# A change to a kernel

A Trainium2 kernel in Tile. Each change is traced through the code before it is run; then its result is given, and at the end why.

## The inputs

From the reference program:

~~~python
D_MODEL = 1024
BATCH = 1
SEQ = 512
DEPTH = 1
HEAD_DIM = 128
HEADS_PER_GROUP = 4
ATTN_GROUPS = ((128, 1), (512, 4), (2048, 16))
N_ATTN_GROUPS = len(ATTN_GROUPS)
ATTN_HEADS = HEADS_PER_GROUP * N_ATTN_GROUPS
ATTN_QK_WIDTH = ATTN_HEADS * HEAD_DIM
ATTN_OUT_WIDTH = HEADS_PER_GROUP * HEAD_DIM
BLOCK = 128
ROPE_THETA = 500000.0
ROPE_DIM = HEAD_DIM // 4
SSM_WIDTH = 512
SSM_GROUP = 16
SSM_GROUPS = SSM_WIDTH // SSM_GROUP
SSM_STATE = 64
DT_MIN = 0.001
DT_MAX = 0.1
D_FF = -(-8 * D_MODEL // (3 * 256)) * 256
PLE_DIM = 256
EPS = 1e-6
IN_WIDTH = 3 * ATTN_QK_WIDTH + SSM_WIDTH + 2 * D_MODEL
kernel_name = "hybrid_dilated_attn_s5_gated_block"
~~~

The reference program's inputs, by name, type and shape:

~~~text
x: float32 [1, 512, 1024]
p: float32 [1, 1, 512, 256]
positions: int32 [1, 512]
g_mix: float32 [1, 1024]
w_in: float32 [1, 1024, 7168]
a_re: float32 [1, 32, 64]
a_im: float32 [1, 32, 64]
log_dt: float32 [1, 32]
b_re: float32 [1, 32, 64, 16]
b_im: float32 [1, 32, 64, 16]
c_re: float32 [1, 32, 16, 64]
c_im: float32 [1, 32, 16, 64]
d_skip: float32 [1, 32, 16]
w_attn_proj: float32 [1, 512, 1024]
w_glu_a: float32 [1, 512, 1024]
w_glu_b: float32 [1, 512, 1024]
w_out: float32 [1, 1024, 1024]
g_ffn: float32 [1, 1024]
w_ffn_gate: float32 [1, 1024, 2816]
w_ffn_up: float32 [1, 1024, 2816]
w_ffn_down: float32 [1, 2816, 1024]
w_ple_gate: float32 [1, 1024, 1024]
w_ple_proj: float32 [1, 256, 1024]
g_final: float32 [1024]
~~~

## The kernel

This version passes the check below. Parts that the changes do not touch are left out, as marked.

~~~python
import math
from contextlib import ExitStack
import numpy as np
import concourse.bass as bass
import concourse.tile as tile
from concourse import mybir
from concourse._compat import with_exitstack
F32 = mybir.dt.float32
F32R = mybir.dt.float32r
I32 = mybir.dt.int32
AF = mybir.ActivationFunctionType
ALU = mybir.AluOpType
# ... lines 13 to 18 left out
NG = 3
# ... lines 20 to 31 left out
SLOT = 1024
C_ID, C_M0, C_M2, C_E, C_INV, C_SGN, C_N = 0, 128, 512, 640, 656, 657, 658
def make_consts():
    c = np.zeros((P, C_N), np.float32)
    c[:, C_ID:C_ID + P] = np.eye(P)
    j = np.arange(P)
    cur = np.where(j[None, :] >= j[:, None], 0.0, NEG)
    prev = np.where(j[None, :] <= j[:, None], 0.0, NEG)
    c[:, C_M0:C_M0 + 384] = np.concatenate([cur, prev, cur], axis=1)
    causal = j[None, :] >= j[:, None]
    c[:, C_M2:C_M2 + P] = np.where(causal & ((j[None, :] - j[:, None]) % 4 == 0), 0.0, NEG)
    c[:32, C_E:C_E + 16] = np.tile(np.eye(16), (2, 1))
    inv = (500000.0 ** (-np.arange(16) * 2.0 / 32.0)).astype(np.float32)
    c[:32, C_INV] = np.tile(inv, 2)
    c[:16, C_SGN] = -1.0
    c[16:32, C_SGN] = 1.0
    return c
def _two_pi_parts():
    rest = 2.0 * math.pi
    parts = []
    for bits in (10, 23):
        q = math.floor(rest * 2.0**bits) / 2.0**bits
        parts.append(q)
        rest -= q
    parts.append(float(np.float32(rest)))
    return parts
TWO_PI = _two_pi_parts()
@with_exitstack
def kernel_body(
    ctx: ExitStack, tc: tile.TileContext,
    x, p, positions, g_mix, w_in, a_re, a_im, log_dt, b_re, b_im, c_re, c_im, d_skip,
    w_attn_proj, w_glu_a, w_glu_b, w_out, g_ffn, w_ffn_gate, w_ffn_up, w_ffn_down,
    w_ple_gate, w_ple_proj, g_final, consts, out,
):
# ... lines 66 to 87 stand in the diff
    w_ple_gate, w_ple_proj = w_ple_gate[0], w_ple_proj[0]
    out = out[0]
    x_r = x.rearrange("(r i) d -> r i d", r=4)
    p_r = p.rearrange("(r i) d -> r i d", r=4)
    out_r = out.rearrange("(r i) d -> r i d", r=4)
    cpool = ctx.enter_context(tc.tile_pool(name="cpool", bufs=1))
    wpool = ctx.enter_context(tc.tile_pool(name="wpool", bufs=1))
    psum = ctx.enter_context(tc.tile_pool(name="psum", bufs=1, space=bass.MemoryType.PSUM))
    dram = ctx.enter_context(tc.tile_pool(name="dram", bufs=1, space=bass.MemoryType.DRAM))
    apool = ctx.enter_context(tc.tile_pool(name="apool", bufs=1))
    uid = [0]
    def nm(s):
        uid[0] += 1
        return f"{s}_{uid[0]}"
    def mm_ps():
        return psum.tile([P, 512], F32, tag="mm", name=nm("mm"), bufs=4)
    def aux_ps():
        return psum.tile([P, 512], F32, tag="aux", name=nm("aux"), bufs=4)
    chunks = []
    keys = []
    RAW_BUFS, HL_BUFS = 4, 3
    class Weights:
        def __init__(self):
            self.raw = {}
            self.hl = {}
            self.nd = 0
            self.ns = 0
            self.np = 0
        def dma(self):
            i = self.nd
            if i >= len(chunks):
                return
            self.nd += 1
            _, nk, n = chunks[i].shape
            t = wpool.tile([P, SLOT], F32, tag="raw", name=nm("raw"), bufs=RAW_BUFS)
            v = t[:, :nk * n].rearrange("p (k n) -> p k n", n=n)
            nc.sync.dma_start(v, chunks[i])
            self.raw[i] = t
        def split(self):
            i = self.ns
            self.ns += 1
            while self.nd <= i:
                self.dma()
            _, nk, n = chunks[i].shape
            sz = nk * n
# ... lines 133 to 138 left out
            while self.nd < min(i + 1 + RAW_BUFS, len(chunks)):
                self.dma()
        def get(self, key):
            i = self.np
            self.np += 1
            assert keys[i] == key, (keys[i], key)
            self.ahead(1)
            return self.hl.pop(i)
        def ahead(self, n):
            while self.ns < min(self.np + n, len(chunks)):
                self.split()
    ws = Weights()
    def wsrc(w, r0, nk, c0, n):
        return w[r0:r0 + nk * P, c0:c0 + n].rearrange("(k p) n -> p k n", p=P)
    def add(key, w, r0, nk, c0, n):
        keys.append(key)
        chunks.append(wsrc(w, r0, nk, c0, n))
    def add_qk(h):
        for g in range(NG):
            for o in (0, QKW):
                add("qk", w_in, 0, KD, o + (g * NH + h) * HD, HD)
    def add_v(hp, g):
        for k in range(2):
            add("v", w_in, k * 512, 4, 2 * QKW + g * 512 + hp * 256, 256)
    add_v(0, 0)
    for m in range(4):
        add("u", w_in, 0, KD, O_U + P * m, P)
    add_v(0, 1)
    add_v(0, 2)
    add_qk(0)
    add_qk(1)
    add_qk(2)
    for g in range(NG):
        add_v(1, g)
    add_qk(3)
    for mp in range(4):
        for key, o in (("ga", O_GA), ("gs", O_GS)):
            for m in (2 * mp, 2 * mp + 1):
                add(key, w_in, 0, KD, o + P * m, P)
    for mp in range(4):
        for w in (w_attn_proj, w_glu_b, w_glu_a):
            add("mg", w, 0, 4, 256 * mp, 256)
    for m in range(KD):
        add("wo", w_out, 0, KD, P * m, P)
    HF = DFF // 2
    NF = HF // P
    for hf in range(2):
        for f in range(NF):
            for w in (w_ffn_gate, w_ffn_up):
                add("gu", w, 0, KD, hf * HF + f * P, P)
        if hf == 1:
            for c in range(2):
                add("pp", w_ple_proj, 0, 2, 512 * c, 512)
        for m in range(KD):
            add("dn", w_ffn_down, hf * HF, 6, m * P, P)
            add("dn", w_ffn_down, hf * HF + 6 * P, NF - 6, m * P, P)
    for c in range(4):
        for k in range(2):
            add("pg", w_ple_gate, k * 512, 4, 256 * c, 256)
    get = ws.get
# ... lines 199 to 223 stand in the diff
    def gemm(ps, w, c0, act, start=True, stop=True, k0=0):
        wh, wl = w
        ah, al = act
        nk = wh.shape[1]
        for k in range(nk):
            mm3(ps, wh[:, k, c0:c0 + P], wl[:, k, c0:c0 + P], ah[:, k0 + k, :], al[:, k0 + k, :],
# ... lines 230 to 236 stand in the diff
    ones = cpool.tile([P, P], F32, name="ones")
    dve.memset(ones, 1.0)
    halfpi = cpool.tile([P, 1], F32, name="halfpi")
    pool.memset(halfpi, math.pi / 2)
    gmix = cpool.tile([P, KD], F32, name="gmix")
    gffn = cpool.tile([P, KD], F32, name="gffn")
    cosT = cpool.tile([32, T], F32, name="cosT")
    sinT = cpool.tile([32, T], F32, name="sinT")
    warm = psum.tile([P, 512], F32, tag="mm", name="warm", bufs=4)
    for i in range(8):
        nc.tensor.matmul(warm[:, 0:P], lhsT=ones, rhs=ones, start=True, stop=True)
    rs_nat = cpool.tile([P, 4], F32, name="rs_nat")
    rs_res = cpool.tile([P, 4], F32, name="rs_res")
    rs_bc = cpool.tile([P, T], F32, name="rs_bc")
    xn = apool.tile([P, 2, KD, T], F32R, tag="A", name="xn")
    xn_hi, xn_lo = xn[:, 0], xn[:, 1]
    xT_d = dram.tile([D, T], F32, name="xT_d")
    def rsqrt_dve(r, v, t, it):
        V = dve
        V.tensor_scalar(it, v.bitcast(I32), 1, None, op0=ALU.logical_shift_right)
        V.tensor_scalar(r.bitcast(I32), it, -1.0, 1597463007.0, op0=ALU.mult, op1=ALU.add)
        for _ in range(3):
            if v.shape[1] == 1:
                V.scalar_tensor_tensor(t, r, v, r, op0=ALU.mult, op1=ALU.mult)
            else:
                V.tensor_mul(t, r, r)
                V.tensor_mul(t, t, v)
            V.tensor_scalar(t, t, -0.5, 1.5, op0=ALU.mult, op1=ALU.add)
            V.tensor_mul(r, r, t)
    def res(ap):
        return ap.rearrange("p (r i) -> p r i", r=4)
    def nat(ap):
        return ap.rearrange("p (i r) -> p r i", r=4)
    mix = ExitStack()
# ... lines 271 to 278 left out
    par = gate_tile()[:, 0:384].rearrange("p (n g) -> p n g", g=16)
    sb_ = gate_tile()
    ain = sb_[0:16, 0:384].rearrange("q (a n) -> q a n", a=3)
# ... lines 282 to 284 left out
    with tc.tile_pool(name="xpool", bufs=1) as xpool:
# ... lines 286 to 294 left out
        while ws.nd < RAW_BUFS:
# ... lines 296 to 298 left out
        pool.dma_start(ain[:, 0, :], a_re[0].rearrange("(gp g2) p -> gp (g2 p)", g2=2))
        pool.dma_start(ain[:, 1, :], a_im[0].rearrange("(gp g2) p -> gp (g2 p)", g2=2))
# ... lines 301 to 308 left out
        st = xpool.tile([P, 3, 4], F32, name="xstat")
# ... lines 310 to 338 left out
        def square(r):
            junk = xpool.tile([P, D], F32, tag="junk", name=nm("junk"), bufs=1)
            sca.activation(junk, xts[r], AF.Square, accum_out=st[:, 0, r:r + 1])
        wv0 = []
        def v_tile(r):
            if r % 2 == 0:
                pv0.append(mm_ps())
            if not wv0:
                wv0.extend([get("v"), get("v")])
# ... lines 348 to 358 left out
        high(1)
        v_tile(0)
        low(1)
        keep(0)
        turn(2)
        high(2)
        v_tile(1)
        low(2)
        keep(1)
        turn(3)
        high(3)
        v_tile(2)
        low(3)
        ws.ahead(2)
        square(0)
        square(1)
        keep(2)
        v_tile(3)
        square(2)
        square(3)
        keep(3)
        pu = [mm_ps(), mm_ps()]
        gemm(pu[0], get("u"), 0, (xn_hi, xn_lo))
        dve.tensor_scalar(st[:, 1], st[:, 0], 1.0 / D, EPS, op0=ALU.mult, op1=ALU.add)
        rsqrt_dve(rs_nat, st[:, 1], st[:, 2], st_i)
        gemm(pu[1], get("u"), 0, (xn_hi, xn_lo))
        ps = aux_ps()
        for r in range(4):
            mmf(ps[:, r * P:(r + 1) * P], rs_nat[:, r:r + 1].to_broadcast([P, P]), ident)
        sca.copy(rs_bc, ps)
    def reduce_angle(eng, ang, t, n, nh, r, half=False):
        eng.tensor_scalar(t, ang, 1.0 / (2 * math.pi), MAGIC, op0=ALU.mult, op1=ALU.add)
        eng.tensor_scalar(n, t, -MAGIC, None, op0=ALU.add)
# ... lines 392 to 404 stand in the diff
    us = dram.tile([SSMW, 8, 64], F32, name="us")
    kscr = [dram.tile([32, 4, 240], F32, name=f"ks{i}") for i in range(4)]
    yscr = [dram.tile([P, 8, 64], F32, name=f"ys{i}") for i in range(4)]
    u2 = L3b.tile([P, 32, 64], F32, name="u2")
    pw = L3b.tile([P, 2, 16, 9], F32, name="pw")
    pwrev = L3b.tile([P, 2, 16, 8], F32, name="pwrev")
    qj = L3b.tile([P, 2, 16, 9], F32, name="qj")
    Bb = L3b.tile([P, 2, 16, 16], F32, name="Bb")
    bblk = L3b.tile([P, 2, 4, 2, 16], F32, name="bblk")
    CT = L3b.tile([P, 2, 16, 16], F32, name="CT")
    dT = L3b.tile([32, 16], F32, name="dT")
    Hp = L3b.tile([P, 2, 4, 2, 64], F32, name="Hp")
    kp = L3b.tile([32, 4, 240], F32, name="kp")
    def sb(shape, tag, bufs=1):
        return L3b.tile(shape, F32, tag=tag, name=nm(tag), bufs=bufs)
    def rotary_tables():
        V = dve
        ang, at, an, anh = (x[0:32, i] for x in (sb([P, 2, T], "qk", 4), sb([P, 2, T], "qk", 4))
                            for i in range(2))
# ... lines 424 to 437 stand in the diff
        pt = sc[:, 256:320].rearrange("p (g c) -> p g c", c=4)
        pool.memset(bblk, 0.0)
        pool.memset(Hp, 0.0)
# ... lines 441 to 447 stand in the diff
        transpose(ps[0:32, 48:64], din, 16)
        nxt = [0]
        def new():
            nxt[0] += 1
            return par[:, nxt[0] - 1, :]
        lr, li, ld = new(), new(), new()
        dve.tensor_copy(par[:, 0:3, :], ps[:, 0:48].rearrange("p (a g) -> p a g", a=3))
        dve.tensor_copy(dT, ps[0:32, 48:64])
        for i in range(2):
            psc = aux_ps()
            for q in range(4):
                mmf(psc[:, q * P:(q + 1) * P], cst_in[i][:, q].rearrange("p a b -> p (a b)"), ident)
            v = psc.rearrange("p (q j c) -> p q j c", j=2, c=16)
# ... lines 461 to 467 stand in the diff
        V.tensor_scalar(t, ld, 1.0 / math.log(2.0), MAGIC, op0=ALU.mult, op1=ALU.add)
        V.tensor_scalar(k, t, -MAGIC, None, op0=ALU.add)
        ln2_hi = 0.693145751953125
        V.scalar_tensor_tensor(r, k, -ln2_hi, ld, op0=ALU.mult, op1=ALU.add)
        V.scalar_tensor_tensor(r, k, -(math.log(2.0) - ln2_hi), r, op0=ALU.mult, op1=ALU.add)
        V.tensor_scalar(e, r, 1.0 / 5040, 1.0 / 720, op0=ALU.mult, op1=ALU.add)
        for c in (120, 24, 6, 2, 1, 1):
# ... lines 475 to 481 stand in the diff
        fi = L3b.tile([P, 2, 16], I32, name="fi")
        for i, kk in enumerate((k1, k)):
            V.tensor_scalar(f1, kk, 127.0, 8388608.0, op0=ALU.add, op1=ALU.mult)
# ... lines 485 to 491 stand in the diff
        V.tensor_scalar(t, t, 1.0 / 256, None, op0=ALU.mult)
        V.tensor_scalar(em, t, 1.0 / 9, 1.0, op0=ALU.mult, op1=ALU.add)
        for c in (8, 7, 6, 5, 4, 3, 2):
# ... lines 495 to 507 stand in the diff
        sn, cs = new(), new()
# ... lines 509 to 515 stand in the diff
        V.tensor_scalar(cm1, cm1, -2.0, None, op0=ALU.mult)
        V.tensor_scalar(mag, em, 1.0, None, op0=ALU.add)
        V.tensor_mul(nr, em, cm1)
# ... lines 519 to 525 stand in the diff
        V.tensor_copy(pw[:, 1, :, 1], ni)
        den, zr, zi = new(), f1, e
        V.tensor_mul(den, lr, lr)
        V.tensor_mul(t, li, li)
        V.tensor_add(den, den, t)
        V.reciprocal(den, den)
        V.tensor_mul(zr, nr, lr)
        V.tensor_mul(t, ni, li)
        V.tensor_add(zr, zr, t)
        V.tensor_mul(zr, zr, den)
        V.tensor_mul(zi, ni, lr)
# ... lines 537 to 543 stand in the diff
        G.tensor_mul(Bb[:, 0], bst[:, 0], zrb)
        G.tensor_mul(bt, bst[:, 1], zib)
        G.tensor_sub(Bb[:, 0], Bb[:, 0], bt)
# ... lines 547 to 553 stand in the diff
                br = tab[:, 0, :, b:b + 1].to_broadcast([P, 16, a])
                bi = tab[:, 1, :, b:b + 1].to_broadcast([P, 16, a])
                dr, di = tab[:, 0, :, 1 + b:1 + b + a], tab[:, 1, :, 1 + b:1 + b + a]
                tt = pt[:, :, :a]
                V.tensor_mul(dr, src_r, br)
                V.tensor_mul(tt, src_i, bi)
                V.tensor_sub(dr, dr, tt)
# ... lines 561 to 576 stand in the diff
        Bp = sb([P, 2, 4, 8, 16], "Bp", 2)
        sh = [P, 4, 8, 16]
        prr = pwrev[:, 0, gs, :].unsqueeze(3).to_broadcast(sh)
        pri = pwrev[:, 1, gs, :].unsqueeze(3).to_broadcast(sh)
        br = Bb[:, 0, gs, :].unsqueeze(2).to_broadcast(sh)
        bi = Bb[:, 1, gs, :].unsqueeze(2).to_broadcast(sh)
        tb = sb([P, 4, 8, 16], "tb")
# ... lines 584 to 601 stand in the diff
            for g in range(4):
                mmf(ps[:, g * P:(g + 1) * P], BpT[:, i, g],
                    u2[:, 8 * q + 2 * g:8 * q + 2 * g + 2, :].rearrange("p a k -> p (a k)"))
            pv = ps.rearrange("p (g a k) -> p g a k", g=4, a=2)
            for g2 in range(2):
# ... lines 607 to 613 stand in the diff
        Cp = sb([P, 2, 4, 9, 16], "Cp", 2)
        front[q][1] = Cp
        tb = sb([P, 4, 9, 16], "tc")
        sh = [P, 4, 9, 16]
        pcr = pw[:, 0, gs, :].unsqueeze(3).to_broadcast(sh)
        pci = pw[:, 1, gs, :].unsqueeze(3).to_broadcast(sh)
        cr = CT[:, 0, gs, :].unsqueeze(2).to_broadcast(sh)
        ci = CT[:, 1, gs, :].unsqueeze(2).to_broadcast(sh)
        G.tensor_mul(Cp[:, 0], pcr, cr)
        G.tensor_mul(tb, pci, ci)
        G.tensor_sub(Cp[:, 0], Cp[:, 0], tb)
        yield G.lag(-4)
        G.tensor_mul(Cp[:, 1], pci, cr)
        G.tensor_mul(tb, pcr, ci)
        G.tensor_add(Cp[:, 1], Cp[:, 1], tb)
        G.tensor_scalar(Cp[:, 1], Cp[:, 1], -1.0, None, op0=ALU.mult)
        for i in range(2):
# ... lines 631 to 637 stand in the diff
                mmf(ps[0:32, g * P:(g + 1) * P], bblk[:, i, g].rearrange("p a c -> p (a c)"),
                    Cp[:, i, g, 0:8, :].rearrange("p d c -> p (d c)"), i == 0, i == 1)
        sca.copy(kp[:, :, 112:240], ps[0:32].rearrange("p (g n) -> p g n", g=4))
        dd = sb([32, 4, 16], "dd")
# ... lines 642 to 652 stand in the diff
                    toep[16 * s:16 * s + 16, :, g2, :],
                    kscr[q][16 * g2:16 * g2 + 16, :, (7 - s) * 16:(7 - s) * 16 + P])
        yield 4
    def ssm_states(q):
        G = pool
        gs = slice(4 * q, 4 * q + 4)
        w = front[q][0]
        wv = w.rearrange("p a g (K j) -> p a g K j", j=8)
        L = sb([P, 3, 4, 8, 8], "Lst")
        S = sb([P, 3, 4, 8], "Sst")
        W8 = sb([P, 2, 4, 8], "W8")
        ta = sb([P, 2, 4, 8], "ta")
        tb2 = sb([P, 2, 4, 8], "tb2")
        sh8 = [P, 2, 4, 8]
        G.memset(L[:, :, :, :, 0], 0.0)
        G.memset(S[:, :, :, 0], 0.0)
        G.tensor_copy(L[:, 1:3, :, :, 1], wv[:, :, :, :, 0])
        G.tensor_scalar(L[:, 0, :, :, 1], wv[:, 1, :, :, 0], -1.0, None, op0=ALU.mult)
        l8r = pw[:, 0, gs, 8].unsqueeze(1).unsqueeze(3).to_broadcast(sh8)
        l8i = pw[:, 1, gs, 8].unsqueeze(1).unsqueeze(3).to_broadcast(sh8)
        for j in range(1, 8):
            G.tensor_mul(ta, L[:, 1:3, :, :, j], l8r)
            G.tensor_mul(tb2, L[:, 0:2, :, :, j], l8i)
            G.tensor_add(ta, ta, tb2)
            if j < 7:
                G.tensor_add(L[:, 1:3, :, :, j + 1], ta, wv[:, :, :, :, j])
# ... lines 679 to 684 stand in the diff
        l64i = qj[:, 1, gs, 8].unsqueeze(1).to_broadcast(sh1)
        G.tensor_copy(S[:, 1:3, :, 1], W8[:, :, :, 0])
        G.tensor_scalar(S[:, 0, :, 1], W8[:, 1, :, 0], -1.0, None, op0=ALU.mult)
        for K in range(1, 7):
            G.tensor_mul(ta[:, :, :, 0], S[:, 1:3, :, K], l64r)
            G.tensor_mul(tb2[:, :, :, 0], S[:, 0:2, :, K], l64i)
            G.tensor_add(ta[:, :, :, 0], ta[:, :, :, 0], tb2[:, :, :, 0])
            G.tensor_add(S[:, 1:3, :, K + 1], ta[:, :, :, 0], W8[:, :, :, K])
            G.tensor_scalar(S[:, 0, :, K + 1], S[:, 2, :, K + 1], -1.0, None, op0=ALU.mult)
            yield G.lag(-4)
        shf = [P, 4, 8, 8]
        qr = qj[:, 0, gs, 0:8].unsqueeze(2).to_broadcast(shf)
        qi = qj[:, 1, gs, 0:8].unsqueeze(2).to_broadcast(shf)
        ft = sb(shf, "ft")
        for i in range(2):
            s1 = S[:, 1 + i].unsqueeze(3).to_broadcast(shf)
            s0 = S[:, i].unsqueeze(3).to_broadcast(shf)
            G.tensor_mul(ft, s1, qr)
            G.tensor_add(L[:, 1 + i], L[:, 1 + i], ft)
            G.tensor_mul(ft, s0, qi)
            for g2 in range(2):
                sl = slice(64 * g2, 64 * g2 + 64)
# ... lines 707 to 715 stand in the diff
            o = ps[:, g * P:(g + 1) * P]
            for i in range(2):
                mmf(o, Cp[:, i, g, 1:9, :].rearrange("p d c -> p (d c)"),
                    Hp[:, i, g].rearrange("p a k -> p (a k)"), i == 0, False)
# ... lines 720 to 725 stand in the diff
        yield 3
        for g in range(8):
            nc.sync.dma_start(yF[16 * g:16 * g + 16, q, :].rearrange("c (s k) -> c s k", s=8),
                              yscr[q].rearrange("(s c) g k -> g c s k", c=16)[g])
        yield 1
    def together(*gens):
        live = [[pe_now[0], g] for g in gens]
        while live:
            for item in list(live):
                if item[0] <= pe_now[0]:
                    try:
                        item[0] = pe_now[0] + next(item[1])
                    except StopIteration:
                        live.remove(item)
            if live:
                yield max(0.0, min(i[0] for i in live) - pe_now[0])
    def ssm_main():
        yield from ssm_prep()
        yield from together(ssm_inputs(0), ssm_outputs(0))
        for q in range(4):
            if q < 3:
                yield from together(ssm_states(q), ssm_inputs(q + 1))
                yield from together(ssm_y(q), ssm_outputs(q + 1))
            else:
                yield from ssm_states(q)
                yield from ssm_y(q)
    qk = {}
    vt = {}
# ... lines 754 to 759 stand in the diff
            n = 256 if b < 3 else 128
            dst = pa if b < 2 else pb
            mmf(dst[:, (b % 2) * 256:(b % 2) * 256 + n], q0[:, 1, b * P:(b + 1) * P],
                q0[:, 0, b * P:b * P + n])
        m0 = cst[:, C_M0:C_M0 + 256]
        for b in range(4):
            n = 256 if b < 3 else 128
# ... lines 767 to 773 stand in the diff
                sl = slice(r * P, (r + 1) * P)
                mmf(ps[:, sl], qq[:, 1, sl], qq[:, 0, sl])
            for r in range(4):
                c0 = 896 + 512 * g + P * r
# ... lines 778 to 784 stand in the diff
        g1 = st[:, 896:1408]
        g2 = st[:, 1408:1920]
        def comb(E, dst, op):
            d3 = dst[:, 0:384].rearrange("p (b c) -> p b c", c=P)
            E.tensor_tensor(nat(dst), res(g1), res(g2), op=op)
            E.tensor_tensor(d3, d3, curA, op=op)
            E.tensor_tensor(dst[:, 384:512], dst[:, 384:512], cur4[3], op=op)
            d3 = dst[:, P:512].rearrange("p (b c) -> p b c", c=P)
# ... lines 793 to 805 stand in the diff
        m3 = mb[:, 0:384].rearrange("p (b c) -> p b c", c=P)
# ... lines 807 to 824 stand in the diff
            sl = slice(b * P, (b + 1) * P)
            mmf(o0[:, sl], v0[:, b, hc], cur4[b], True, b == 0)
            if b:
                mmf(o0[:, sl], v0[:, b - 1, hc], st[:, 256 * (b - 1) + P:256 * b], False, True)
        sca.copy(attnF[:, h], o0)
        o1 = aux_ps()
        for r in range(4):
            sl = slice(r * P, (r + 1) * P)
# ... lines 833 to 844 stand in the diff
        dve.stream_shuffle(sh, a, swap16)
        if g > 0:
            dve.tensor_mul(res(sh), res(sh), nat(sinT))
            dve.tensor_mul(res(a), res(a), nat(cosT))
        else:
            dve.tensor_mul(sh, sh, sinT)
            dve.tensor_mul(a, a, cosT)
# ... lines 852 to 857 stand in the diff
                gemm(ps, get("qk"), 0, (xn_hi, xn_lo))
                if i == 0:
                    if g > 0:
                        dve.tensor_mul(res(t[:, i]), nat(ps), nat(rs_bc))
                    else:
                        dve.tensor_mul(t[:, i], ps, rs_bc)
                elif g > 0:
                    sca.copy(res(t[:, i]), nat(ps))
                else:
                    sca.copy(t[:, i], ps)
                rotary(t[0:32, i], g)
                tick()
            qk[h, g] = t
    def v_evac(t, pv, g, b):
# ... lines 872 to 877 stand in the diff
            wh, wl = get("v")
            for b in range(4):
                o = pv[b // 2][:, (b % 2) * 256:(b % 2) * 256 + 256]
                for kk in range(4):
                    k = 4 * kh + kk
                    if g > 0:
                        ah, al = (nat(xx[:, k, :])[:, b] for xx in (xn_hi, xn_lo))
                    else:
                        ah, al = (xx[:, k, b * P:(b + 1) * P] for xx in (xn_hi, xn_lo))
                    mm3(o, ah, al, wh[:, kk, :], wl[:, kk, :], kh == 0 and b % 2 == 0 and kk == 0,
                        kh == 1 and b % 2 == 1 and kk == 3)
                if b == 1:
                    ws.ahead(2)
                    tick()
                if kh == 1 and b % 2 == 1:
                    v_evac(t, pv[b // 2], g, b - 1)
                    v_evac(t, pv[b // 2], g, b)
            tick()
        vt[hp, g] = t
    t = sb([P, 4, 256], "vt", 3)
    for b in range(4):
        v_evac(t, pv0[b // 2], 0, b)
    vt[0, 0] = t
    spawn(rotary_tables())
    spawn(ssm_main())
    for m in range(4):
        if m < 2:
            ps = pu[m]
        else:
            ps = mm_ps()
            gemm(ps, get("u"), 0, (xn_hi, xn_lo))
        if m == 1:
            pr = aux_ps()
            for r in range(4):
                mmf(pr[:, r:r + 1], nat(rs_bc)[:, r], ident[:, 0:1])
            dve.tensor_copy(rs_res, pr[:, 0:4])
        usb = sb([P, 8, 64], "w", 2)
        dve.tensor_mul(usb, ps.rearrange("p (k s) -> p s k", s=8),
                             rs_bc.rearrange("p (k s) -> p s k", s=8))
        nc.sync.dma_start(us[m * P:(m + 1) * P], usb)
        tick()
    for g in (1, 2):
        do_v(0, g)
        if g == 1:
            for s in range(8):
                nc.sync.dma_start(u2[16 * s:16 * s + 16],
# ... lines 924 to 930 stand in the diff
    gate_t = {}
    gate_order = [(key, 2 * mp + j) for mp in range(4) for key in ("ga", "gs") for j in range(2)]
    def late_gate_tile():
        return M.tile([P, T], F32, tag="gate", name=nm("gate"), bufs=16 - NG_EARLY)
    def do_gates(n, new):
        for _ in range(n):
            key, m = gate_order.pop(0)
            ps = mm_ps()
            gemm(ps, get(key), 0, (xn_hi, xn_lo))
            t = new()
            dve.tensor_mul(t, ps, rs_bc)
            sca.activation(t, t, AF.Sigmoid)
            gate_t[key, m] = t
            tick()
    do_gates(NG_EARLY, gate_tile)
    drain()
    mid.close()
    R = ctx.enter_context(tc.tile_pool(name="R", bufs=1, side="right"))
    h1T = R.tile([P, KD, T], F32, name="h1T")
    mg = ExitStack()
    M = mg.enter_context(tc.tile_pool(name="M", bufs=1))
    at = M.tile([P, 2, 4, T], F32R, name="at")
    yt = M.tile([P, 2, 4, T], F32R, name="yt")
    nc.sync.dma_start(h1T, xT_d.rearrange("(k p) t -> p k t", p=P))
    for src, dst in ((attnF, at), (yF, yt)):
        for k in range(4):
            sca.copy(dst[:, 0, k], src[:, k])
            dve.tensor_sub(dst[:, 1, k], src[:, k], dst[:, 0, k].bitcast(F32))
    do_gates(16 - NG_EARLY, late_gate_tile)
    mT = apool.tile([P, 2, KD, T], F32R, tag="A", name="mT")
    for mp in range(4):
        wa, wgb, wga = get("mg"), None, None
        pa = [mm_ps(), mm_ps()]
        for j in range(2):
            gemm(pa[j], wa, j * P, (at[:, 0], at[:, 1]))
        wgb = get("mg")
# ... lines 967 to 969 left out
        wga = get("mg")
# ... lines 971 to 1000 left out
    for m in range(KD):
        ps = mm_ps()
        gemm(ps, get("wo"), 0, (mT[:, 0], mT[:, 1]))
        dve.tensor_add(h1T[:, m], h1T[:, m], ps)
        sca.activation(h1g[:, 0, m], h1T[:, m], AF.Copy, scale=gffn[:, m:m + 1])
# ... lines 1006 to 1015 left out
    def rms2_a():
        ps = aux_ps()
        for b in range(4):
            mmf(ps[:, b:b + 1], ssq[:, b * P:(b + 1) * P], ones[:, 0:1])
        dve.tensor_scalar(st2[:, 0], ps[:, 0:4], 1.0 / D, EPS, op0=ALU.mult, op1=ALU.add)
        rsqrt_dve(st2[:, 1], st2[:, 0], st2[:, 2], st2_i)
    def rms2_b():
        ps = aux_ps()
# ... lines 1024 to 1031 left out
    for hf in range(2):
        for f in range(NF):
            pg = mm_ps()
            gemm(pg, get("gu"), 0, (h1g[:, 0], h1g[:, 1]))
# ... lines 1036 to 1038 left out
            gemm(pu, get("gu"), 0, (h1g[:, 0], h1g[:, 1]))
# ... lines 1040 to 1058 left out
        if hf == 1:
            late = L4.tile([P, 2, 4, D], F32, tag="B", name="late")
            h3, proj = late[:, 0], late[:, 1]
            for c in range(2):
                wph, wpl = get("pp")
# ... lines 1064 to 1070 left out
        for m in range(KD):
            ps = mm_ps()
            gemm(ps, get("dn"), 0, (act[:, 0], act[:, 1]), stop=False)
            gemm(ps, get("dn"), 0, (act[:, 0], act[:, 1]), start=False, k0=6)
# ... lines 1075 to 1083 left out
    def finish(c, r, pv, pt_):
# ... lines 1085 to 1090 left out
        sca.activation(jk, h3[:, r, cs], AF.Square, accum_out=ssf[:, r, c:c + 1])
    def rms_out(r0):
        ss, v, rs, t1 = (fst[:, i, r0:r0 + 2] for i in range(4))
        dve.reduce_sum(ss, ssf[:, r0:r0 + 2, :], axis=AX.X)
        dve.tensor_scalar(v, ss, 1.0 / D, EPS, op0=ALU.mult, op1=ALU.add)
        rsqrt_dve(rs, v, t1, fst_i[:, r0:r0 + 2])
    def write_out(r, hh, on_dve):
# ... lines 1098 to 1102 left out
        else:
            sca.activation(h3[:, r, hs], h3[:, r, hs], AF.Copy, scale=rs)
            pool.tensor_mul(h3[:, r, hs], h3[:, r, hs], gfin[:, hs])
        nc.sync.dma_start(out_r[r][:, hs], h3[:, r, hs])
    for c in range(4):
# ... lines 1108 to 1125 left out
        if c < 3:
            for kh in range(2):
                wp[kh] = get("pg")
# ... lines 1129 to 1137 left out
        else:
            for kh in range(2):
                wp[kh] = get("pg")
# ... lines 1141 to 1161 left out
def kernel(**inputs):
# ... lines 1163 to 1168 left out
    arrays, args = {}, []
    data = {name: _np.ascontiguousarray(inputs[name]) for name in _INS}
    data["consts"] = make_consts()
    for name, a in data.items():
        arrays[f"in_{name}_dram"] = a
        args.append(nc.dram_tensor(f"in_{name}_dram", a.shape, _mybir.dt.from_np(a.dtype), kind="ExternalInput").ap())
    for i, (shape, dtype) in enumerate(_OUTS):
        dt = _mybir.dt.from_np(_np.dtype(dtype))
        args.append(nc.dram_tensor(f"out_{i}_dram", shape, dt, kind="ExternalOutput").ap())
    with _tile.TileContext(nc) as tc:
        kernel_body(tc, *args)
# ... lines 1180 to 1182 left out
~~~

## The check

Each version is built for the chip and then run in the instruction-level simulator with its race detector on. The run must end, and the outputs must be finite and agree with the reference within bounds. A version can fail by a data race, a semaphore race, a deadlock, NaN or inf, wrong values, a read of memory that it has not written, or a refusal by the build. The simulator fills memory that was never written with NaN and refuses most reads of bytes that still belong to an earlier tile. Tile gives a tile its slot at its first write; tiles of one tag take their slots in the order in which the code first writes them, while other ready work may be reordered; a deadlock over slots is found when the kernel is built. The race detector takes semaphore waits and drains, with what follows from them, as order. Queue order serves between TensorE's matmuls and transposes, except in the row-tile case below; on another engine it does not order a compute instruction's write after an earlier compute instruction's read, whatever the distance. It also counts as data races, when nothing orders them, two engines on one PSUM bank and 32-partition quadrant, reads included; two matmuls from different row tiles of one tiling mode into one bank and quadrant; and two Pool instructions in which different Q7 cores both read or both write the same 16 partitions, the cores being counted from each operand's start partition. A wait on an engine's compute instruction covers its earlier compute instructions. Most reads of SBUF or PSUM bytes last written under another tensor's name are refused, padding included.

## Change 1, to the kernel above

~~~diff
--- before.py
+++ after.py
@@ -66,22 +66,36 @@
     nc = tc.nc
     ctx.enter_context(tc.manual_schedule())
     pe_now = [0.0]
+    ready = {}
+    def tile_name(ap):
+        return getattr(ap, "tensor", ap).name
+    def when(*aps):
+        return max([ready.get(tile_name(a), 0.0) for a in aps if hasattr(a, "free_size")], default=0.0)
+    def after(*aps, extra=0.3):
+        return max(0.0, when(*aps) - pe_now[0] + extra)
     class Engine:
-        def __init__(self, eng, fixed, per):
-            self.eng, self.fixed, self.per, self.free = eng, fixed, per, 0.0
+        def __init__(self, eng, fixed, per, per1):
+            self.eng, self.fixed, self.per, self.per1 = eng, fixed, per, per1
+            self.free, self.func = 0.0, None
         def __getattr__(self, name):
             fn = getattr(self.eng, name)
             if name == "dma_start":
                 return fn
             def call(dst, *args, **kw):
-                self.free = max(self.free, pe_now[0]) + self.fixed + self.per * dst.free_size()
+                per = self.per1 if name in ("tensor_scalar", "tensor_copy", "memset") else self.per
+                start = max(self.free, pe_now[0], when(*args, *kw.values()))
+                if name == "activation" and args[1] not in (AF.Copy, AF.Square, self.func):
+                    self.func = args[1]
+                    start += 1.3
+                self.free = start + self.fixed + per * dst.free_size()
+                ready[tile_name(dst)] = self.free + 0.13
                 return fn(dst, *args, **kw)
             return call
         def lag(self, extra=0.0):
-            return max(0.05, self.free - pe_now[0] + extra)
-    dve = Engine(nc.vector, 0.12, 0.00105)
-    pool = Engine(nc.gpsimd, 0.2, 0.0021)
-    sca = Engine(nc.scalar, 0.1, 0.0009)
+            return max(0.0, self.free - pe_now[0] + extra)
+    dve = Engine(nc.vector, 0.07, 0.00104, 0.00055)
+    pool = Engine(nc.gpsimd, 0.1, 0.0024, 0.0024)
+    sca = Engine(nc.scalar, 0.1, 0.00085, 0.00085)
     x, p, w_in = x[0], p[0, 0], w_in[0]
     w_attn_proj, w_glu_a, w_glu_b, w_out = w_attn_proj[0], w_glu_a[0], w_glu_b[0], w_out[0]
     w_ffn_gate, w_ffn_up, w_ffn_down = w_ffn_gate[0], w_ffn_up[0], w_ffn_down[0]
@@ -199,25 +213,30 @@
     bg = []
     def spawn(gen, delay=0.0):
         bg.append([pe_now[0] + delay, gen])
-    def tick():
+    def tick(limit=3.0):
         for item in list(bg):
-            if item[0] <= pe_now[0]:
+            while item[0] <= pe_now[0] and dve.lag() < limit and sca.lag() < limit:
                 try:
                     item[0] = next(item[1]) + pe_now[0]
                 except StopIteration:
                     bg.remove(item)
-    def drain():
-        while bg:
-            pe_now[0] = max(pe_now[0], min(i[0] for i in bg))
-            tick()
+                    break
+    done = set()
+    def drain(*keys):
+        while bg and not (keys and done.issuperset(keys)):
+            pe_now[0] = max(pe_now[0] + 0.05, min(i[0] for i in bg))
+            tick(1e9)
+    def pe_step(ps, cost, *aps):
+        pe_now[0] = max(pe_now[0], when(*aps)) + cost
+        ready[tile_name(ps)] = pe_now[0] + 0.13
     def mmf(ps, lhsT, rhs, start=True, stop=True):
-        pe_now[0] += max(0.0017 * rhs.free_size(), 0.21)
+        pe_step(ps, max(0.0017 * rhs.free_size(), 0.21), lhsT, rhs)
         nc.tensor.matmul(ps, lhsT=lhsT, rhs=rhs, start=start, stop=stop)
     def transpose(ps, src, n=P):
-        pe_now[0] += 0.22
+        pe_step(ps, 0.22, src)
         nc.tensor.transpose(ps, src, ident[:n, :n])
     def mm3(ps, lh, ll, rh, rl, start, stop):
-        pe_now[0] += 3 * max(0.216 * rh.free_size() / 512, 0.107)
+        pe_step(ps, 3 * max(0.216 * rh.free_size() / 512, 0.107), lh, ll, rh, rl)
         nc.tensor.matmul(ps, lhsT=lh, rhs=rh, start=start, stop=False)
         nc.tensor.matmul(ps, lhsT=lh, rhs=rl, start=False, stop=False)
         nc.tensor.matmul(ps, lhsT=ll, rhs=rh, start=False, stop=stop)
@@ -230,7 +249,7 @@
                 start and k == 0, stop and k == nk - 1)
             if k == 3:
                 ws.ahead(2)
-            if k % 2 == 1 and k < nk - 1:
+            if k < nk - 1:
                 tick()
     cst = cpool.tile([P, C_N], F32, name="cst")
     ident = cst[:, C_ID:C_ID + P]
@@ -392,13 +411,13 @@
         eng.tensor_scalar(t, n, 2.0**-11, MAGIC, op0=ALU.mult, op1=ALU.add)
         eng.tensor_scalar(nh, t, -MAGIC, 2.0**11, op0=ALU.add, op1=ALU.mult)
         eng.tensor_sub(n, n, nh)
-        yield 2
+        yield 0.0
         src = ang
         for c in TWO_PI:
             for m in (nh, n):
                 eng.scalar_tensor_tensor(r, m, -c, src, op0=ALU.mult, op1=ALU.add)
                 src = r
-            yield 1
+            yield 0.0
         eng.tensor_scalar(r, r, math.pi, -math.pi, op0=ALU.min, op1=ALU.max)
     mid = ExitStack()
     L3b = mid.enter_context(tc.tile_pool(name="L3b", bufs=1))
@@ -424,14 +443,14 @@
         ar = sb([32, T], "rsh")
         V.tensor_copy(ang, pos_i)
         V.tensor_scalar(ang, ang, cst[0:32, C_INV:C_INV + 1], None, op0=ALU.mult)
-        yield 2
+        yield 0.0
         yield from reduce_angle(V, ang, at, an, anh, ar)
-        yield 2
+        yield after(ar, extra=0.0)
         sca.activation(sinT, ar, AF.Sin)
         V.tensor_scalar(sinT, sinT, cst[0:32, C_SGN:C_SGN + 1], None, op0=ALU.mult)
         V.scalar_tensor_tensor(at, ar, -1.0, ar, op0=ALU.mult, op1=ALU.max)
         sca.activation(cosT, at, AF.Sin, scale=-1.0, bias=halfpi[0:32])
-        yield 1
+        yield 0.0
     def ssm_prep():
         sc = sb([P, 4, 9, 16], "tb").rearrange("p a b c -> p (a b c)")
         bt = sc[:, 0:256].rearrange("p (g c) -> p g c", c=16)
@@ -441,7 +460,7 @@
         pool.memset(kp, 0.0)
         dve.tensor_copy(ain[:, 2, :].rearrange("q (g p) -> q g p", g=2),
                               ldt.unsqueeze(2).to_broadcast([16, 2, 64]))
-        yield 1
+        yield after(ain)
         ps = aux_ps()
         for i in range(3):
             transpose(ps[:, i * 16:(i + 1) * 16], ain[:, i, :], 16)
@@ -461,7 +480,7 @@
             for g2 in range(2):
                 sl = slice(64 * g2, 64 * g2 + 64)
                 sca.copy(CT[sl, i], v[sl, :, g2, :])
-        yield 2
+        yield 0.0
         V = dve
         k, t, r, e, f1, dt = new(), new(), new(), new(), new(), new()
         V.tensor_scalar(ld, ld, -170.0, 88.0, op0=ALU.max, op1=ALU.min)
@@ -475,7 +494,7 @@
             V.tensor_mul(e, e, r)
             V.tensor_scalar(e, e, 1.0 / c, None, op0=ALU.add)
             if c == 24:
-                yield 0.1
+                yield 0.0
         k1 = t
         V.tensor_scalar(k1, k, -126.0, 127.0, op0=ALU.max, op1=ALU.min)
         V.tensor_sub(k, k, k1)
@@ -485,7 +504,7 @@
             V.tensor_copy(fi[:, i, :], f1)
         V.tensor_mul(dt, e, fi[:, 0, :].bitcast(F32))
         V.tensor_mul(dt, dt, fi[:, 1, :].bitcast(F32))
-        yield 1
+        yield 0.0
         em, th = new(), new()
         V.tensor_mul(t, lr, dt)
         V.tensor_scalar(t, t, -104.0, 88.0, op0=ALU.max, op1=ALU.min)
@@ -495,13 +514,13 @@
             V.tensor_mul(em, em, t)
             V.tensor_scalar(em, em, 1.0 / c, 1.0, op0=ALU.mult, op1=ALU.add)
             if c == 4:
-                yield 0.1
+                yield 0.0
         V.tensor_mul(em, em, t)
         for i in range(8):
             V.scalar_tensor_tensor(em, em, 2.0, em, op0=ALU.add, op1=ALU.mult)
             if i == 3:
-                yield 0.1
-        yield 1
+                yield 0.0
+        yield 0.0
         V.tensor_mul(th, li, dt)
         n, nh, rr = new(), new(), new()
         yield from reduce_angle(V, th, t, n, nh, rr)
@@ -509,7 +528,7 @@
         sca.activation(sn, rr, AF.Sin, scale=0.5)
         V.scalar_tensor_tensor(t, rr, -1.0, rr, op0=ALU.mult, op1=ALU.max)
         sca.activation(cs, t, AF.Sin, scale=-0.5, bias=halfpi)
-        yield 1
+        yield after(par)
         sn2, cm1, mag, nr, ni = new(), new(), new(), new(), new()
         V.tensor_mul(sn2, sn, cs)
         V.tensor_mul(cm1, sn, sn)
@@ -519,7 +538,7 @@
         V.tensor_add(nr, nr, cm1)
         V.tensor_add(nr, nr, em)
         V.scalar_tensor_tensor(ni, sn2, 2.0, mag, op0=ALU.mult, op1=ALU.mult)
-        yield 0.1
+        yield 0.0
         pool.memset(pw[:, 0, :, 0], 1.0)
         pool.memset(pw[:, 1, :, 0], 0.0)
         V.tensor_scalar(pw[:, 0, :, 1], nr, 1.0, None, op0=ALU.add)
@@ -537,7 +556,7 @@
         V.tensor_mul(t, nr, li)
         V.tensor_sub(zi, zi, t)
         V.tensor_mul(zi, zi, den)
-        yield 0.1
+        yield 0.0
         G = pool
         zrb = zr.unsqueeze(2).to_broadcast([P, 16, 16])
         zib = zi.unsqueeze(2).to_broadcast([P, 16, 16])
@@ -547,7 +566,7 @@
         G.tensor_mul(Bb[:, 1], bst[:, 1], zrb)
         G.tensor_mul(bt, bst[:, 0], zib)
         G.tensor_add(Bb[:, 1], Bb[:, 1], bt)
-        yield 0.1
+        yield 0.0
         def powers(tab):
             for a, b in ((1, 1), (2, 2), (4, 4)):
                 src_r, src_i = tab[:, 0, :, 1:1 + a], tab[:, 1, :, 1:1 + a]
@@ -561,16 +580,15 @@
                 V.tensor_mul(di, src_r, bi)
                 V.tensor_mul(tt, src_i, br)
                 V.tensor_add(di, di, tt)
-                yield 0.1
+                yield 0.0
         yield from powers(pw)
         for s in range(8):
             G.tensor_copy(pwrev[:, :, :, s], pw[:, :, :, 7 - s])
         G.tensor_copy(qj[:, :, :, 0], pw[:, :, :, 0])
         V.tensor_copy(qj[:, :, :, 1], pw[:, :, :, 8])
         yield from powers(qj)
-        yield 1
+        yield 0.0
     front = {q: [None, None, None] for q in range(4)}
-    fixed = {}
     def ssm_inputs(q):
         V = dve
         gs = slice(4 * q, 4 * q + 4)
@@ -584,18 +602,21 @@
         V.tensor_mul(Bp[:, 0], prr, br)
         V.tensor_mul(tb, pri, bi)
         V.tensor_sub(Bp[:, 0], Bp[:, 0], tb)
-        yield 0.1
+        yield 0.0
         V.tensor_mul(Bp[:, 1], prr, bi)
         V.tensor_mul(tb, pri, br)
         V.tensor_add(Bp[:, 1], Bp[:, 1], tb)
-        yield V.lag(1)
+        yield after(Bp)
+        if q:
+            while ("states", q - 1) not in done:
+                yield 0.5
         BpT = sb([P, 2, 4, P], "BpT")
         for i in range(2):
             ps = aux_ps()
             for g in range(4):
                 transpose(ps[:, g * P:(g + 1) * P], Bp[:, i, g].rearrange("p s c -> p (s c)"))
             sca.copy(BpT[:, i], ps.rearrange("p (g n) -> p g n", g=4))
-        yield sca.lag(1)
+        yield after(BpT)
         w = sb([P, 2, 4, 64], "w", 2)
         for i in range(2):
             ps = aux_ps()
@@ -607,7 +628,7 @@
                 sl = slice(64 * g2, 64 * g2 + 64)
                 sca.copy(w[sl, i], pv[sl, :, g2, :])
         front[q][0] = w
-        yield sca.lag(0.5)
+        yield after(w)
     def ssm_outputs(q):
         G, V = pool, dve
         gs = slice(4 * q, 4 * q + 4)
@@ -631,7 +652,7 @@
             for g2 in range(2):
                 sl = slice(64 * g2, 64 * g2 + 64)
                 sca.copy(bblk[sl, i, :, g2, :], Bb[sl, i, gs])
-        yield G.lag(1)
+        yield after(Cp, bblk)
         ps = aux_ps()
         for g in range(4):
             for i in range(2):
@@ -642,11 +663,14 @@
         V.tensor_mul(dd, dT[:, gs].unsqueeze(2).to_broadcast([32, 4, 16]),
                      cst[0:32, C_E:C_E + 16].unsqueeze(1).to_broadcast([32, 4, 16]))
         V.tensor_add(kp[:, :, 112:128], kp[:, :, 112:128], dd)
-        yield 3
+        yield after(kp)
         nc.sync.dma_start(kscr[q], kp)
+        if q:
+            while ("y", q - 1) not in done:
+                yield 0.5
         toep = sb([P, 4, 2, P], "Bp", 2)
         front[q][2] = toep
-        yield 4
+        yield 2.5
         for s in range(8):
             for g2 in range(2):
                 nc.sync.dma_start(
@@ -679,6 +703,7 @@
                 G.tensor_scalar(L[:, 0, :, :, j + 1], L[:, 2, :, :, j + 1], -1.0, None, op0=ALU.mult)
             else:
                 G.tensor_add(W8, ta, wv[:, :, :, :, 7])
+                done.add(("states", q))
             yield G.lag(-4)
         sh1 = [P, 2, 4]
         l64r = qj[:, 0, gs, 8].unsqueeze(1).to_broadcast(sh1)
@@ -707,9 +732,8 @@
                 G.tensor_add(Hp[sl, i, :, g2, :].rearrange("p g (K j) -> p g K j", j=8),
                              L[sl, 1 + i], ft[sl])
             yield G.lag(-4)
-        fixed[q] = G.free
     def ssm_y(q):
-        yield max(0.1, fixed[q] - pe_now[0] + 1.5)
+        yield after(Hp)
         _, Cp, toep = front[q]
         ps = aux_ps()
         for g in range(4):
@@ -720,6 +744,7 @@
             for g2 in range(2):
                 mmf(o[:, g2 * 64:g2 * 64 + 64], toep[:, g, g2], u2[:, 8 * q + 2 * g + g2, :],
                     False, g2 == 1)
+        done.add(("y", q))
         y2 = sb([P, 8, 64], "w", 2)
         sca.activation(y2, ps.rearrange("p (g k) -> p g k", k=64), AF.Gelu_apprx_tanh)
         nc.sync.dma_start(yscr[q], y2)
@@ -754,6 +779,9 @@
     def attention(h):
         G, V = pool, dve
         q0, q1, q2 = (qk[h, g] for g in range(3))
+        if h:
+            while ("attention", h - 1) not in done:
+                yield 0.3
         st = sb([P, 1920], "st")
         pa, pb = aux_ps(), aux_ps()
         for b in range(4):
@@ -767,7 +795,7 @@
             src = pa if b < 2 else pb
             V.scalar_tensor_tensor(st[:, b * 256:b * 256 + n], src[:, (b % 2) * 256:(b % 2) * 256 + n],
                                    rs_nat[:, b:b + 1], m0[:, :n], op0=ALU.mult, op1=ALU.add)
-        yield 0.1
+        yield 0.0
         for g, qq, mcol in ((0, q1, C_M0), (1, q2, C_M2)):
             ps = aux_ps()
             for r in range(4):
@@ -778,7 +806,8 @@
                 V.scalar_tensor_tensor(st[:, c0:c0 + P], ps[:, r * P:(r + 1) * P], rs_res[:, r:r + 1],
                                        cst[:, mcol:mcol + P], op0=ALU.mult, op1=ALU.add)
             if g == 0:
-                yield 0.1
+                yield 0.0
+        done.add(("scores", h))
         cur4 = [st[:, 256 * b:256 * b + P] for b in range(4)]
         curA = st[:, 0:768].rearrange("p (b c) -> p b c", c=256)[:, :, 0:P]
         prevA = st[:, 0:768].rearrange("p (b c) -> p b c", c=256)[:, :, P:256]
@@ -793,13 +822,13 @@
             E.tensor_tensor(d3, d3, prevA, op=op)
         mx = sb([P, T], "mx")
         comb(V, mx, ALU.max)
-        yield V.lag(1)
+        yield after(mx)
         ps = aux_ps()
         for b in range(4):
             transpose(ps[:, b * P:(b + 1) * P], mx[:, b * P:(b + 1) * P])
         mq = sb([P, 4], "mq")
         V.reduce_max(mq, ps.rearrange("p (b c) -> p b c", c=P), axis=AX.X)
-        yield V.lag(1)
+        yield after(mq)
         mb = aux_ps()
         for b in range(4):
             mmf(mb[:, b * P:(b + 1) * P], mq[:, b:b + 1].to_broadcast([P, P]), ident)
@@ -807,18 +836,18 @@
         V.tensor_sub(curA, curA, m3)
         V.tensor_sub(cur4[3], cur4[3], mb[:, 384:512])
         V.tensor_sub(prevA, prevA, mb[:, P:512].rearrange("p (b c) -> p b c", c=P))
+        yield after(st, extra=0.0)
         sca.activation(st[:, 0:896], st[:, 0:896], AF.Exp, scale=SCALE)
-        yield 0.1
         V.tensor_sub(res(g1), res(g1), nat(mb))
         V.tensor_sub(res(g2), res(g2), nat(mb))
+        yield after(st, extra=0.0)
         sca.activation(st[:, 896:1920], st[:, 896:1920], AF.Exp, scale=SCALE)
         dn = sb([P, T], "mx")
-        yield 0.1
         comb(G, dn, ALU.add)
-        yield max(V.lag(2.5), sca.lag(1))
         while (h // 2, 2) not in vt:
-            yield 2
+            yield 1.0
         v0, v1, v2 = (vt[h // 2, g] for g in range(3))
+        yield after(st, v0, v1, v2)
         hc = slice((h % 2) * P, (h % 2) * P + P)
         o0 = aux_ps()
         for b in range(4):
@@ -833,12 +862,12 @@
             mmf(o1[:, sl], v1[:, r, hc], g1[:, sl], True, False)
             mmf(o1[:, sl], v2[:, r, hc], g2[:, sl], False, True)
         V.tensor_add(nat(attnF[:, h]), nat(attnF[:, h]), res(o1))
-        yield G.lag(1)
+        yield after(dn)
         dps = aux_ps()
         mmf(dps, ones, dn)
         V.reciprocal(dn, dps)
         G.tensor_mul(attnF[:, h], attnF[:, h], dn)
-        yield 1
+        done.add(("attention", h))
     swap16 = [(i + 16) % 32 for i in range(32)]
     def rotary(a, g):
         sh = L3b.tile([32, T], F32, tag="rsh", name=nm("rsh"), bufs=1)
@@ -852,6 +881,8 @@
         dve.tensor_add(a, a, sh)
     def do_qk(h):
         for g in range(NG):
+            if h and g:
+                drain(("scores", h - 1))
             t = sb([P, 2, T], "qk", 4)
             for i in range(2):
                 ps = mm_ps()
@@ -872,6 +903,8 @@
         sca.activation(t[:, b, :], pv[:, (b % 2) * 256:(b % 2) * 256 + 256], AF.Copy,
                              scale=(rs_res if g else rs_nat)[:, b:b + 1])
     def do_v(hp, g):
+        if hp:
+            drain(("attention", 1))
         t = sb([P, 4, 256], "vt", 3)
         pv = [mm_ps(), mm_ps()]
         for kh in range(2):
@@ -924,7 +957,7 @@
                                   us.rearrange("(g c) s k -> s c g k", c=16)[s])
     for h in range(4):
         do_qk(h)
-        spawn(attention(h), 3)
+        spawn(attention(h), after(*(qk[h, g] for g in range(NG))))
         if h == 2:
             for g in range(NG):
                 do_v(1, g)
~~~

### Trace

1. Hunks in order.
- Header: adds `ready`, `tile_name`, `when`, `after`; `Engine` gains `per1`, `func`, and readiness bookkeeping. No memory is touched.
- Scheduling helpers: `tick(limit)` loops per generator, `done`, `drain(*keys)`, `pe_step`. They change emission order only.
- `gemm`: a tick after every k but the last.
- `reduce_angle`, `rotary_tables`, `ssm_prep`: yield lengths.
- `ssm_inputs`: waits for `("states", q-1)` before BpT and w (tags BpT, w).
- `ssm_outputs`: waits for `("y", q-1)` before toep (tag Bp).
- `ssm_states`, `ssm_y`: set keys; `fixed` goes.
- `attention`: serialised on `("attention", h-1)`, yields moved around the two Exp calls (tags st, mx, mq, aux).
- `do_qk`, `do_v`: drains before tags qk and vt are reused. The spawn delay changes.

2. What can break? Engine operands, shapes and addresses are unchanged; only emission order moves. Tile derives the waits from that order. The hazards traced below are a reader emitted before its writer, a slot request emitted before the last reader of the old tile, and a Python loop that never ends.

3. Does the bookkeeping run? `when` keeps only arguments with `free_size`, so None, enums and `swap16` are skipped. For `sca.activation(st, st, AF.Exp, scale=SCALE)`, `args[1]` is the function. `fixed` was used only in the two removed lines. `after(ain)` and `after(par)` take names already bound. It runs on what is printed.

4. Can `tick` spin? `while item[0] <= pe_now[0]` with `yield 0.0` repeats, but every zero yield makes progress. The polling waits yield 0.5, 0.3 and 1.0, which put `item[0]` above `pe_now`. `together` yields the minimum remaining time, and its pollers also sit above `pe_now`. Generators call `mmf` and `transpose`, which do not tick, so none is re-entered. `drain` adds at least 0.05 per pass. Closed.

5. Can the keys wait on each other? `do_qk(1)`, g=1 needs scores 0, which has no predecessor. `do_qk(2)` needs scores 1, hence attention 0, hence `vt[0,2]`, set by `do_v(0,2)` before the loop. `do_v(1,0)` drains attention 1, which needs the same vt. `do_qk(3)` needs scores 2, hence attention 1, already done. Attention 2 polls for `vt[1,2]`, set before `do_qk(3)`. States q is a partner of inputs q+1, and y q of outputs q+1. No cycle.

6. Tag qk, four slots. First writes are R1, R2 (rotary), a0, a1, a2, b0, b1, b2, c0. a2 and b0 take the slots of R1 and R2. b1 needs a0, and `drain(("scores", 0))` stands before it. b2 needs a1, and c0 needs a2, all read by then. c1 needs b0, after scores 1. `done.add(("scores", h))` follows the last `mmf` on q1 and q2. Closed, provided rotary has finished; see step 9.

7. Tag vt, three slots: vt[0,0], vt[0,1], vt[0,2]. `do_v(1,0)` now drains attention 1 first. Serialisation means attention 0 has finished too, so every `mmf` on the old tiles is emitted. Tags st, mx and mq have one slot; attention h starts after attention h-1 is complete, and dn follows the transposes and `reduce_max` chain of mx. Tag w, two slots: w(q+1) comes after states q has emitted its last `wv` read at j=7, where the key is set. y2(q) finds w(q+1) in one slot and the other already read. Tag Bp: toep(q+1) comes after y(q), and Bp(q) is already transposed. Closed.

8. aux has four slots. Which tiles live across a yield? Only `mb`, from its transposing `mmf` to `V.tensor_sub(res(g2), ...)`, now over `yield after(st, extra=0.0)`. ssm blocks allocate and read their banks without a yield between. One attention runs at a time, so at most one of four is pinned and the others can be returned from the free pool. The read of mb after a yield also existed in the old text, but the bound here rests on the count of one.

9. The riskiest order: does `ssm_inputs(0)` read `u2` before the `nc.sync.dma_start(u2...)` lines, which come after `do_v(0, 1)`? No key guards this, and DMA does not set `ready`.
PE time from spawn to those DMAs: m=1 four `mmf`, 0.84; m=2 and m=3 eight mm3 of 0.648 each, 10.4; `do_v(0,1)` 32 mm3 of 0.324, 10.4. About 21.6, plus transposes run by the generators.
DVE work before the read: rotary at 512 columns, two at 0.35, reduce_angle about 5.9, tail about 1, near 8. Preparation, roughly 100 operations at 0.087, near 9. Pool's six Bb operations at 0.71 give 4.3, and `powers` takes its temporary `pt` from the same tile as Pool's `bt`, so the model makes DVE wait. `powers` twice, 4. Bp, six at 0.60, 3.6. The sum is about 29, before any weight split on DVE.
The block then yields `after(Bp)`, transposes, and yields `after(BpT)`, so its emission needs `pe_now` past about 30.

10. Could `pe_now` jump there early? `pe_step` may raise it to a weight tile's readiness, but `dve.lag() < limit` keeps DVE near 3 ahead plus a segment, and `ws.ahead(2)` splits two chunks early, one u chunk costing 5.2 of PE time. Large stalls are not expected, and splits also delay the preparation. No `drain` occurs with hp=0. The split lines are partly left out, so the margin of roughly 8 is an estimate. Rotary, first in `bg`, ends near 10, before `do_qk(0)` reads cosT and before a2 needs one of its slots.

11. gate-tag slots: par and `sb_` belong to `ssm_prep`, finished long before `do_gates(NG_EARLY, gate_tile)`. `drain()` with no keys empties `bg` before `mid.close()`, so `attnF`, `yF` and the L3b tiles are complete.

12. Cross-engine reads: `comb(G, dn, ALU.add)` now directly follows the second Exp in the text and still reads st after both Exp calls; Tile orders it. Pool touches SBUF only. Partition ranges did not change.

13. Weighing: keys close the slot reuse of qk, vt, w, Bp and st. The riskiest access is the `u2` read in `ssm_inputs(0)`, held only by modelled time: `yield after(Bp)` and `yield after(BpT)` place it beyond the DMA lines. The forecast is a pass, with that margin and slot pressure as the residual doubt.

Verdict before the run: it passes the check (chance of passing: 80 in 100).

### Result

The version passed the check.

## Why change 1 passed

A near version deadlocked:

~~~text
DeadlockException: Deadlock detected!
Tile qk_145_1270 (needed by I-1308, InstTensorTensor from kernel.py::92) is waiting for a slot of tag 'qk' of pool 'L3b' (bufs=4); all of that tag's slots are held by qk_101_906, qk_112_1005, qk_123_1092, qk_134_1179.
Tile raw_154_1331 (needed by I-1332, InstDMACopy from kernel.py::138) is waiting for a slot of tag 'raw' of pool 'wpool' (bufs=4); all of that tag's slots are held by raw_132_1153, raw_138_1197, raw_143_1250, raw_149_1288.
If the tiles on a line above must be live at the same time, raise bufs= for their tag or give some of them another tag.
  line 1194, in kernel: with _tile.TileContext(nc) as tc:
~~~

From that version to this one (the hunks that bear on the fault; 7 others are left out):

~~~diff
--- before.py
+++ after.py
@@ -222,7 +222,8 @@
                     bg.remove(item)
                     break
-    def drain():
-        while bg:
-            pe_now[0] = max(pe_now[0] + 0.1, min(i[0] for i in bg))
+    done = set()
+    def drain(*keys):
+        while bg and not (keys and done.issuperset(keys)):
+            pe_now[0] = max(pe_now[0] + 0.05, min(i[0] for i in bg))
             tick(1e9)
     def pe_step(ps, cost, *aps):
@@ -796,4 +808,5 @@
             if g == 0:
                 yield 0.0
+        done.add(("scores", h))
         cur4 = [st[:, 256 * b:256 * b + P] for b in range(4)]
         curA = st[:, 0:768].rearrange("p (b c) -> p b c", c=256)[:, :, 0:P]
@@ -869,4 +882,6 @@
     def do_qk(h):
         for g in range(NG):
+            if h and g:
+                drain(("scores", h - 1))
             t = sb([P, 2, T], "qk", 4)
             for i in range(2):
~~~

The easiest place to break was the emission order around tag `qk`, which has `bufs=4`. A tile's slot returns only after its last reader, and those readers are the score matmuls in `attention(h)`, emitted whenever `tick` lets the generator run. With `tick(limit)` and readiness-based yields, PE-side code can reach the next `do_qk` tile first.

The fixing lines are `if h and g: drain(("scores", h - 1))` in `do_qk` and `done.add(("scores", h))` after the last score block. They force the readers into the program before the request that takes one of their slots.

The near version has neither line. Its message shows `qk_145_1270` waiting while `qk_101_906`, `qk_112_1005`, `qk_123_1092` and `qk_134_1179` hold every slot. The name counters rise by 11 each time. The two rotary tiles are named back to back, so the holders come from `do_qk`. Likely they are the three tiles of head 0 and the first of head 1, with attention 0 not yet emitted; the message does not name the heads. The `raw` wait is likely a consequence of the blocked stream.

The message shows half of the deciding rule: all of a tag's slots are held while another tile needs one; that deadlocks when the readers that would free one cannot run before that tile's first write. The other keys guard `vt`, `w`, `Bp` and `st` in the same way; no run shows what dropping any one alone does.

On a chip. No chip run of this version is shown, and a pass in the simulator leaves that open.

The trace in hindsight. The forecast was right. Step 6 decided it: it walked tag `qk` through four slots, found that b1 needs a0, and closed it with the scores drain; the near run bears this out. Step 5 showed that the keys form no cycle. Step 9 has a false reason: `ready[tile_name(dst)] = self.free + 0.13` overwrites, so DVE's own `V.tensor_mul(tt, src_i, bi)` replaces Pool's time for that tile before `tt` is read, and `pt` does not make DVE wait for Pool; the Bp operations do, through `Bb` and `pwrev`. Its DVE sum also leaves out the 0.13 that `ready` puts before each dependent operation, which by itself makes about 29 too low. The PE sum in step 9 recounts: 0.84 + 10.4 + 10.4 is about 21.6. Steps 9 and 10 rest on the modelled clock and on left-out split lines, a guess that step 10 admits. Step 13 ranks the `u2` read as riskiest; the result settles that it held in this build, though not by how much, while the near run failed at `qk` instead. The pass also settles the slot doubt of step 8 for this build.

To carry over. When a change alters when background generators emit their instructions under `manual_schedule`, list for each rotating tag the tile whose slot the next first write needs, and find the line that forces that tile's last access to be emitted earlier, or show that this access depends on nothing held up behind that write. A modelled time is not such a line.
